# A change to a kernel

A Trainium2 kernel in raw Bass. Each change is traced through the code before it is run; then its result is given, and at the end why.

## The inputs

From the reference program:

~~~python
D_MODEL = 1024
BATCH = 1
SEQ = 128
DEPTH = 1
DEC_BATCH = 1
DEC_SEQ = 128
PAST_LEN = 128
GRID_W = 64
POOL_WIDTH = 512
POOL_GROUPS = 4
POOL_GROUP_DIM = POOL_WIDTH // POOL_GROUPS
POOL_WINDOWS = (2, 4, 8, 16)
RWKV_WIDTH = 512
RWKV_HEAD_SIZE = 64
RWKV_HEADS = RWKV_WIDTH // RWKV_HEAD_SIZE
DECAY_LORA = 64
AAA_LORA = 64
GATE_LORA = 128
N_EXPERTS = 32
TOP_K = 4
D_FF = 1024
SWIGLU_ALPHA = 1.702
SWIGLU_LIMIT = 7.0
RMS_EPS = 1e-6
GN_EPS = 1e-5 * RWKV_HEAD_SIZE
N_MOD = 6
OFF_R = POOL_WIDTH
OFF_MERGE = OFF_R + 3 * RWKV_WIDTH + 2 * DECAY_LORA + 2 * AAA_LORA + GATE_LORA
IN_COLS = OFF_MERGE + 2 * D_MODEL
SHIFT_COLS = OFF_MERGE - OFF_R
kernel_name = "pool_birwkv7_moe_prefix_dit"
~~~

The reference program's inputs, by name, type and shape:

~~~text
x_prompt: float32 [1, 128, 1024]
x_sample: float32 [1, 128, 1024]
state_fwd: float32 [1, 1, 8, 64, 64]
state_bwd: float32 [1, 1, 8, 64, 64]
c: float32 [1, 1024]
c_ctx: float32 [1024]
w_mod: float32 [1, 1024, 6144]
b_mod: float32 [1, 6144]
norm_mix_w: float32 [1, 1024]
w_in: float32 [1, 1024, 4480]
b_merge: float32 [1, 2048]
pool_w: float32 [1, 4, 128, 128]
pool_scale: float32 [1, 512]
w_pool_out: float32 [1, 512, 1024]
shift_mu: float32 [1, 1920]
decay_w0: float32 [1, 2, 512]
decay_w2: float32 [1, 2, 64, 512]
iclr_a0: float32 [1, 2, 512]
iclr_a2: float32 [1, 2, 64, 512]
gate_w2: float32 [1, 128, 512]
k_k: float32 [1, 512]
k_a: float32 [1, 512]
r_k: float32 [1, 8, 64]
ln_x_w: float32 [1, 512]
ln_x_b: float32 [1, 512]
w_rwkv_out: float32 [1, 512, 1024]
w_o: float32 [1, 1024, 1024]
norm_ffn_w: float32 [1, 1024]
router_w: float32 [1, 1024, 32]
router_b: float32 [1, 32]
expert_w_gu: float32 [1, 32, 1024, 2048]
expert_b_gu: float32 [1, 32, 2048]
expert_w_down: float32 [1, 32, 1024, 1024]
expert_b_down: float32 [1, 32, 1024]
norm_final_w: float32 [1024]
~~~

## The kernel

This version passes the check below. Parts that the changes do not touch are left out, as marked.

~~~python
import concourse.bass as bass
from concourse import mybir
from contextlib import ExitStack
F32 = mybir.dt.float32
I32 = mybir.dt.int32
U32 = mybir.dt.uint32
ALU = mybir.AluOpType
ACT = mybir.ActivationFunctionType
AX = mybir.AxisListType
P = 128
D = 1024
T = 128
NS = 2
TT = NS * T
KT = D // P
POOLW = 512
RW = 512
NT = RW // P
HS = 64
GRID_W = 64
RCOLS = 3 * RW + 3 * P
RTILES = RCOLS // P
OFF_M = POOLW + RCOLS
WINDOWS = (2, 4, 8, 16)
NE = 32
FF = 1024
SLOTS = 64
# ... lines 28 to 33 left out
GN_EPS = 1e-5 * HS
RING = 12
FRING = 8
CW = 2048
# ... lines 38 to 45 stand in the diff
MW = D // MG
ORDER = [12, 13, 14, 4, 5, 6, 7, 0, 1, 2, 3, 8, 9, 10, 11]
POS = {t: n for n, t in enumerate(ORDER)}
def front_chunks():
    out, at = [], {}
    def add(kind, i, slot):
        if kind == "A":
            out.append(("w_mod", 0, 2 * D, i, slot, ("moda_mm", i + 1)))
        elif kind == "B":
            out.append(("w_mod", D * (2 + i // MC), D, 2 * (i % MC), slot, ("modb_mm", i + 1)))
        elif kind == "R":
            n = 256 if i < RTILES // 2 else P
            done = max(POS[t] for t in (2 * i, 2 * i + 1) if t < RTILES) + 1
            out.append(("w_in", POOLW + 256 * i, n, 0, slot, ("proj_done", done)))
        elif kind == "P":
            out.append(("w_in", 256 * i, 256, 0, slot, ("pu_mm", i + 1)))
        elif kind == "M":
            out.append(("w_in", OFF_M + 256 * i, 256, 0, slot, ("merge_mm", 2 * i + 2)))
        elif kind == "PO":
            out.append(("w_pool_out", 512 * i, 512, 0, slot, ("pout_mm", 4 * i + 4)))
        elif kind == "RO":
            out.append(("w_rwkv_out", 512 * i, 512, 0, slot, ("rout_mm", 4 * i + 4)))
        else:
            out.append(("w_o", 256 * i, 256, 0, slot, ("wo_mm", 2 * i + 2)))
        at[kind, i] = len(out) - 1
    for i in range(8):
        add("A", i, i)
    for n, k in enumerate((("R", 6), ("R", 7), ("B", 0), ("R", 2), ("B", 1), ("B", 2), ("R", 3), ("B", 3), ("B", 4), ("R", 0),
# ... lines 74 to 79 left out
        add("B", i, i - 8)
    for i, slot in enumerate((2, 3, 4, 5, 6, 7, 6, 7)):
        add("M", i, slot)
# ... lines 83 to 89 stand in the diff
CHUNKS, AT = front_chunks()
NF = len(CHUNKS)
def slot_of(c):
# ... lines 93 to 97 left out
USE = [sum(slot_of(b) == slot_of(c) for b in range(c + 1)) for c in range(NF)]
FRONT_USES = [sum(slot_of(c) == s for c in range(NF)) for s in range(RING)]
def trunk_kernel(nc, A, O, scratch):
    ctx = ExitStack()
    sems = {}
    def S(name):
        if name not in sems:
            sems[name] = ctx.enter_context(nc.semaphore(name))
        return sems[name]
    def sb(name, shape, dt=F32):
        return ctx.enter_context(nc.sbuf_tensor(name, shape, dt))
    ring = sb("ring", [P, RING, CW])
    ident = sb("ident", [P, P])
    ones = sb("ones", [P, P])
    upp = sb("upp", [P, P])
# ... lines 113 to 122 stand in the diff
    eidx = sb("eidx", [P, P])
    iota3 = sb("iota3", [P, 3])
    thr3 = sb("thr3", [P, 3])
# ... lines 126 to 135 stand in the diff
    hsum = sb("hsum", [P, 32])
    epsr = sb("epsr", [P, 1])
    epsg = sb("epsg", [P, 1])
    moda = sb("moda", [P, 2, KT, NS])
    modb = sb("modb", [P, 4, KT, NS])
    modt = sb("modt", [P, 4, KT, NS])
    gcol = sb("gcol", [P, 4, NS, KT])
    grow = rows_a[0:4 * NS * KT, :]
# ... lines 144 to 150 stand in the diff
    bt = sb("bt", [P, 2, NS, NT, T])
    kt_ = sb("kt_", [P, 2, NS, NT, T])
    vt = sb("vt", [P, NS, RW])
    s0t = sb("s0t", [P, 2 * NT, HS])
    pms = sb("pms", [P, 2 * NT])
    fin = sb("fin", [P, 2, NT])
    gate = sb("gate", [P, NT, TT])
    corr = sb("corr", [P, NT, TT])
    pmT = sb("pmT", [P, 4, TT])
# ... lines 160 to 167 left out
    tri = em[:, 512:512 + 2 * (T + 1)].rearrange("p (d t) -> p d t", d=2)
    rawf = raw[:].rearrange("p c t -> p (c t)")
    so = spare[:].rearrange("p (c k) -> p c k", c=2 * NT)
    zs = rawf.rearrange("p (d i v) -> p d i v", d=2, i=2 * NT)
    us = pr[:, 8:12, :].rearrange("p c t -> p (c t)").rearrange("p (d q h v) -> p d q h v", d=2, q=NT, h=2)
    hst = corr[:, 0, :]
    mrow_a = corr[:].rearrange("p c t -> p (c t)")[:, 0:2 * MW].rearrange("p (g n) -> p g n", g=2)
# ... lines 175 to 179 left out
    pooled = ring[:, 11, 1024:2048].rearrange("p (g t) -> p g t", g=4)
    Um = ring[:, 8:10, :].rearrange("p g (m t) -> p (g m) t", m=16)
    Ym = ring[:, 0:2, :].rearrange("p g (m t) -> p (g m) t", m=16)
    YTm = ring[:, 4:6, :].rearrange("p g (m t) -> p (g m) t", m=16)
    Lf = ring[:, 10, 0:1024]
    Yl = ring[:, 10, 1024:2048]
    mt5 = ring[:, 11, :].rearrange("p (n q t) -> p n q t", n=8, q=NT)
# ... lines 187 to 190 left out
    def kqm(s, d):
        return ring[:, (6, 8)[s] + d, :].rearrange("p (h q k t) -> p h q k t", h=2, q=NT, k=2)
    def qbm(s):
        return ring[:, 10 + s, :].rearrange("p (d h q t) -> p d h q t", d=2, h=2, q=NT)
    xn = ring[:, 8, :].rearrange("p (s c) -> p s c", s=NS)
    junk = ring[:, 9, :].rearrange("p (s c) -> p s c", s=NS)
    bfin = raw[:].rearrange("p c t -> p (c t)").rearrange("p (d q t) -> p d q t", d=2, q=NT)
    bkt = pr[:, 0:8, :].rearrange("p c t -> p (c t)").rearrange("p (j d c) -> p j d c", j=2, d=2)
    area = qr[:].rearrange("p d s c k t -> p (d s c k t)")
    merge = ring[:, 2:4, :].rearrange("p g (m t) -> p (g m) t", m=KT)
    x2t = bt[:].rearrange("p d s c t -> p (d s c t)").rearrange("p (s c) -> p s c", s=NS)
    x1T = [(pmT, raw)[k // 4][:, k % 4, :] for k in range(KT)]
# ... lines 203 to 210 stand in the diff
    bdn = area[:, 512:1024]
    bdg = area[:, 3072:4096].rearrange("p (s n) -> p s n", s=NS)
    gt2 = [spare[:], poolw[:].rearrange("p g t -> p (g t)")]
    wfin = [s0t[:].rearrange("p i v -> p (i v)"), pband[:].rearrange("p g t -> p (g t)")]
    rtw = sb("rtw", [P, KT, NE])
    rtb = sb("rtb", [NE, 1])
    xg = gate[:].rearrange("p c t -> p (c t)")[:, 0:512].rearrange("p (k h s) -> p k h s", k=4, h=2)
    xgt = raw[:].rearrange("p c t -> p (c t)")[:, 0:512]
    quad = sb("quad", [P, NE])
# ... lines 220 to 233 stand in the diff
    idxf = sb("idxf", [P, NS, 8])
    tw = sb("tw", [P, NS, 4])
    twn = sb("twn", [P, NS, 4])
    sel = sb("sel", [P, NS, NE])
# ... lines 238 to 244 stand in the diff
    cnt = sb("cnt", [NE, 8])
    fl = sb("fl", [NE, 3])
    posc = sb("posc", [NE, 3])
    oh16 = sb("oh16", [NE, 3, EXTRA])
    e16 = sb("e16", [NE, 2, EXTRA])
    item = sb("item", [1, ITEMS + 1], I32)
    base = sb("base", [P, ITEMS])
# ... lines 252 to 262 stand in the diff
        n = CHUNKS[c][2]
        rt = min(KT, CW // n)
        return ring[:, slot_of(c), 0:rt * n].rearrange("p (k n) -> p k n", k=rt)
    def arrived(eng, c):
        eng.wait_ge(S(f"slot{slot_of(c)}_full"), 16 * USE[c])
    rwv = {n: A[n] for n in ("w_in", "w_mod", "w_pool_out", "w_rwkv_out", "w_o")}
# ... lines 269 to 274 left out
    AFTER = {n: i + 1 for names in (
        ("prmT", "xnT", "prbT", "pcnt", "gate0", "gate1", "s0", "norm", "inorm", "vt0", "vt1", "rk", "pooled", "mixed"),
        ("grow", "mean", "var", "istd", "shift", "shiftb", "logits", "sums", "rank", "count", "pos", "list")) for i, n in enumerate(names)}
    DONE = {n: i + 1 for i, n in enumerate(("shift", "rws", "sqsum", "r2", "sel", "top", "extra", "comb", "e16", "combT", "items"))}
# ... lines 279 to 281 left out
    def _(sp):
        sp.dma_start(x[:, 0, :], A["x_prompt"][0]).then_inc(S("x_in"), 16)
        sp.dma_start(x[:, 1, :], A["x_sample"][0]).then_inc(S("x_in"), 16)
        def rows(dst, at, ap, n, s):
            sp.dma_start(dst[at:at + n, :], ap).then_inc(S(s), 16)
# ... lines 287 to 294 left out
        def chunk(c):
            name, c0, n, r0 = CHUNKS[c][0:4]
            src = rwv[name][0].rearrange("(k p) n -> p k n", p=P)
            src = src[:, r0:min(r0 + CW // n, src.shape[1]), c0:c0 + n]
            sp.dma_start(ring_in(c), src).then_inc(S(f"slot{slot_of(c)}_full"), 16)
# ... lines 300 to 318 left out
        for d in range(2):
            sp.dma_start(w2[d][d * HS:(d + 1) * HS, :], A["decay_w2"][0, d]).then_inc(S("lora_in"), 16)
            sp.dma_start(a2[d][d * HS:(d + 1) * HS, :], A["iclr_a2"][0, d]).then_inc(S("lora_in"), 16)
        next_chunk(AT["R", 7])
        sp.dma_start(w0row, A["decay_w0"].to_broadcast([P, 2, RW])).then_inc(S("lora_in"), 16)
        sp.dma_start(gw2, A["gate_w2"][0]).then_inc(S("lora_in"), 16)
        for c in range(AT["R", 7] + 1, AT["R", 3] + 1):
            next_chunk(c)
        for d, n in enumerate(("state_fwd", "state_bwd")):
            for q in range(NT):
                sp.dma_start(s0raw[:, d, q, :].rearrange("v (h k) -> v h k", h=2),
                             A[n][0, 0, 2 * q:2 * q + 2].rearrange("h v k -> v h k")).then_inc(S("state_in"), 16)
        for c in range(AT["R", 3] + 1, AT["M", 0]):
            next_chunk(c)
        sp.dma_start(poolw[:], A["pool_w"][0].rearrange("g c d -> c g d")).then_inc(S("poolw_in"), 16)
        for c in range(AT["M", 0], AT["PO", 0]):
            next_chunk(c)
        sp.dma_start(rtw[:], A["router_w"][0].rearrange("(k p) e -> p k e", p=P)).then_inc(S("router_in"), 16)
        sp.dma_start(rtb[:], A["router_b"].rearrange("o e -> e o")).then_inc(S("router_in"), 16)
        def unit_src(e, u):
            if u < GU_UNITS:
                return A["expert_w_gu"][0][bass.ds(e, 1), 2 * P * u:2 * P * (u + 1), :].rearrange("o (p i) n -> p (o i n)", i=2)
            r = 4 * P * (u - GU_UNITS)
            return A["expert_w_down"][0][bass.ds(e, 1), r:r + 4 * P, :].rearrange("o (p i) n -> p (o i n)", i=4)
        def expert_unit(e, u):
            src = unit_src(e, u)
# ... lines 345 to 358 stand in the diff
        for c in (AT["PO", 0], AT["PO", 1], AT["RO", 0]):
            chunk(c)
        sp.wait_ge(S("u_mm"), 4)
        for i in range(2):
            chunk(AT["WO", i])
# ... lines 364 to 385 stand in the diff
        sp.wait_ge(S("late_dve"), DONE["r2"])
# ... lines 387 to 392 stand in the diff
            for u in range(NU):
                sp.wait_ge(S("chunk_used"), it * NU + (u + 1 - NU))
                expert_unit(e, u)
# ... lines 396 to 402 stand in the diff
            after(e - 1, ONCE[e], e + 1)
            after(e, others, e + 1)
# ... lines 405 to 411 stand in the diff
            expert(it, it)
        sp.wait_ge(S("late_dve"), DONE["items"])
        n_items = sp.value_load(item[0:1, ITEMS:ITEMS + 1], min_val=NE, max_val=NE + EXTRA)
        with sp.Fori(NE - 1, n_items) as it:
            expert(it, sp.value_load(item[0:1, bass.ds(it, 1)], min_val=0, max_val=NE - 1))
# ... lines 417 to 421 left out
    def _(pool):
# ... lines 423 to 431 left out
        def keep(dst, src, pattern, op, fill, b=0, cm=1):
            step(g.affine_select(out=dst, in_=src, compare_op=op, fill=fill, base=b, pattern=pattern,
# ... lines 434 to 479 left out
        def bonus(j):
            src = (bt, kt_)[j]
# ... lines 482 to 491 left out
        signal(g.memset(ring[:, 4:6, :], 0.0), "yz_ready", 2)
# ... lines 493 to 497 left out
        for h in range(2):
            r = slice(h * HS, (h + 1) * HS)
            signal(g.tensor_copy(s0p[r, :, h, :], s0t[r, :, :]), "s0p_ready", h + 1)
        pool.wait_ge(S("y_mm"), 2)
        for s in range(NS):
            pool.dma_start(gbc[:, s, :], scratch[0, s:s + 1, :].to_broadcast([P, D])).then_inc(S("gbc_in"), 16)
        for s in range(NS):
            pool.dma_start(scale2[:, s, :], scratch[2, s:s + 1, :].to_broadcast([P, D])).then_inc(S("mod_in"), 16)
        for s in range(NS):
            pool.dma_start(shift2[s], scratch[3, s:s + 1, :].to_broadcast([P, D])).then_inc(S("mod_in"), 16)
# ... lines 508 to 523 stand in the diff
        tr = nc.tensor.transpose
        pe.wait_ge(S("consts_ready"), IDENT)
        pe.wait_ge(S("rows_a_in"), 96)
        tr(banks[0][:, 0:96], rows_a[:], ident[0:96, 0:96]).then_inc(S("front_mm"), 1)
        for s in range(NS):
            pe.wait_ge(S("xn_ready"), s + 1)
            for k in range(KT):
                b = banks[1 + k // 2]
                last = tr(b[:, (k % 2) * TT + s * T:(k % 2) * TT + (s + 1) * T], xn[:, s, k * P:(k + 1) * P], ident[:])
        last.then_inc(S("front_mm"), 1)
        def mod_rows(kind, b, out, done):
            r = b % MC
            arrived(pe, AT[kind, b])
            w = ring_in(AT[kind, b])
            for k in range(2):
                for j in range(MG):
                    last = mm(out[32 * j:32 * (j + 1), :], cpad[:, 2 * r + k, :], w[:, k, j * MW:(j + 1) * MW],
# ... lines 541 to 547 left out
        for k in range(KT):
# ... lines 549 to 555 left out
            if k == 5:
                pe.wait_ge(S("rows_b_in"), 160)
                tr(banks[0][:, 128:183], rows_b[:], ident[0:55, 0:55]).then_inc(S("front_mm"), 1)
# ... lines 559 to 588 left out
        mm(banks[5][:, :], ones[:], pband[:].rearrange("p g t -> p (g t)"), start=True, stop=True).then_inc(S("front_mm"), 1)
# ... lines 590 to 677 left out
        def vt_turn():
            pe.wait_ge(S("umat_ev"), 8)
            pe.wait_ge(S("mix_done"), RTILES)
# ... lines 681 to 690 left out
        def pool_proj(c):
            pe.wait_ge(S("raw_copied"), RTILES)
# ... lines 693 to 818 left out
        LO, HI = slice(0, HS), slice(HS, P)
# ... lines 820 to 1000 left out
        branch("RO", kk, "rout_mm", range(KT))
        pe.wait_ge(S("late_dve"), DONE["shift"])
        mm(banks[7][:, NE:NE + NS * NE], ones[0:NE, :], lg[0:NE, :, :].rearrange("p s e -> p (s e)"), start=True, stop=True).then_inc(S("late_mm"), 1)
        def x1_turn(c):
            for s in range(NS):
                pe.wait_ge(S("wo_used"), 2 * c + s + 1)
                for k in (2 * c, 2 * c + 1):
                    last = tr(banks[6 + k % 2][:, s * T:(s + 1) * T], x[:, s, k * P:(k + 1) * P], ident[:])
            last.then_inc(S("x1t_mm"), 1)
        def logits(c):
            pe.wait_ge(S("x1a_ready"), c + 1)
            pe.wait_ge(S("x1d_ready"), c + 1)
            for k in (2 * c, 2 * c + 1):
                for s in range(NS):
                    last = mm(banks[4 + s][:, 0:NE], x1T[k][:, s * T:(s + 1) * T], rws[:, s, k, :], start=(k == 0), stop=(k == KT - 1))
            return last
        def start_sums(j):
            s, h = j // 2, j % 2
# ... lines 1019 to 1031 stand in the diff
                    x1_turn(c - 1)
            if c == 1:
                pe.wait_ge(S("late_dve"), DONE["rws"])
            if c:
# ... lines 1036 to 1048 left out
        def gather():
            for s in range(NS):
                for h in range(2):
                    last = mm(banks[6][h * SLOTS:(h + 1) * SLOTS, :], p2[:, s, 0:SLOTS], x2t[:, s, h * 512:(h + 1) * 512],
# ... lines 1053 to 1075 left out
        G, L, DN = banks[4], banks[5], banks[7]
# ... lines 1077 to 1088 left out
        def list_mm():
# ... lines 1090 to 1096 left out
            for s in range(NS):
                for h in range(2):
                    last = mm(banks[7][h * SLOTS:h * SLOTS + NE, 256 + s * T:256 + (s + 1) * T], comb[:, s, :], ident[:], start=True, stop=True)
            last.then_inc(S("late_mm"), 1)
        def down_bias():
            pe.wait_ge(S("late_dve"), DONE["combT"])
            for s in range(NS):
# ... lines 1104 to 1134 stand in the diff
            last.then_inc(S("g_mm"), 1)
            for u in range(at_once, GU_UNITS):
                up_part(u, L, 1, from_once if u in outside else from_ring).then_inc(S("chunk_used"), 1)
            pe.wait_ge(S("sel_ready"), it + 2)
            gather()
            pe.wait_ge(S("act_ready"), it + 1)
            for i in range(4):
                last = tr(G[:, i * P:(i + 1) * P], act_[:, i::4], ident[:])
            last.then_inc(S("actT_done"), 1)
            pe.wait_ge(S("pw_ready"), it + 1)
            for s in range(NS):
                last = tr(L[:, s * T:(s + 1) * T], pw[:, s, :], ident[:])
# ... lines 1147 to 1150 left out
            for u in range(DN_UNITS):
                if GU_UNITS + u in outside:
                    once_in(GU_UNITS + u)
                else:
                    unit_in(it, GU_UNITS + u, skipped)
                w = from_once if GU_UNITS + u in outside else from_ring
                if end:
                    if u == 0:
                        pe.wait_ge(S("pwt_ready"), it + 1)
# ... lines 1160 to 1173 stand in the diff
                pe.wait_ge(S("sele_ready"), it + 2)
                up_bias(L, 2)
                up_bias(G, 0).then_inc(S("sele_used"), 1)
            pe.wait_ge(S("pwt_ready"), it + 1)
            if end:
                for c in range(2):
                    cs = slice(256 * c, 256 * c + 256)
                    for s in range(NS):
                        pe.wait_ge(S("ysb_ready"), it * 4 - 2 * (NE - 1) + (2 * c + s + 1))
                        for h in range(2):
                            r = slice(h * SLOTS, (h + 1) * SLOTS)
                            last = mm(banks[2 * s + h][:, cs], pwt[r, s, :], ysb[s][r, cs], start=False, stop=True, skip_group_check=True)
# ... lines 1186 to 1188 left out
            else:
                next_bias()
                for s in range(NS):
                    pe.wait_ge(S("ysb_ready"), it * NS + (s + 1))
                    for h in range(2):
                        r = slice(h * SLOTS, (h + 1) * SLOTS)
                        last = mm(banks[2 * s + h][:, :], pwt[r, s, :], ysb[s][r, :], start=False, stop=True, skip_group_check=True)
                    last.then_inc(S(("scattered_ctx", "scattered_lat")[s]), 1)
        pe.wait_ge(S("slot1_full"), 16 * (FRONT_USES[1] + 1))
# ... lines 1198 to 1216 stand in the diff
        act.wait_ge(S("x_in"), 32)
        act.wait_ge(S("consts_ready"), IDENT)
        for s in range(NS):
            af(junk[:, s, :], x[:, s, :], ACT.Square, accum_out=stat[:, s:s + 1]).then_inc(S("sq_done"), 1)
        act.wait_ge(S("sq_done"), 2)
        af(stat[:, 2:4], stat[:, 0:2], ACT.Sqrt, bias=epsr[:], scale=1.0 / D).then_inc(S("rms1_ready"), 1)
        act.wait_ge(S("prm_ready"), 1)
        af(csig[:].rearrange("p s k -> p (s k)"), prm[:, 0:16], ACT.Sigmoid).then_inc(S("csig_ready"), 1)
# ... lines 1225 to 1229 left out
        for k in range(4):
            for s in range(NS):
                o = (k % 2) * TT + s * T
                last = af(hnT[:, k, s * T:(s + 1) * T], banks[1 + k // 2][:, o:o + T], ACT.Identity,
                          bias=moda[:, 0, k, s:s + 1], scale=moda[:, 1, k, s:s + 1])
            last.then_inc(S("hna_ready"), 1)
        def raw_out(n):
# ... lines 1237 to 1239 left out
            af(raw[:, n % 4, :], banks[n % 2][:, 0:TT], ACT.Copy).then_inc(S("raw_copied"), 1)
# ... lines 1241 to 1247 left out
        def merge_out(m):
# ... lines 1249 to 1251 left out
            af(merge[:, m, :], unit_bank(m), ACT.Sigmoid, bias=prm[:, 80 + m:81 + m]).then_inc(S("fill_used"), 1)
# ... lines 1253 to 1262 left out
        def gate_out(j):
            act.wait_ge(S("front_mm"), AFTER["gate0"] + j)
            af(gate[:, 2 * j:2 * j + 2, :].rearrange("p c t -> p (c t)"), banks[4 + j][:, :], ACT.Copy).then_inc(S("gate_ready"), 1)
# ... lines 1266 to 1279 left out
        af(pr[:, 12, :], pr[:, 12, :], ACT.Tanh).then_inc(S("th_ready"), 1)
        raw_out(2)
        act.wait_ge(S("mix_done"), POS[14] + 1)
        af(pr[:, 14, :], pr[:, 14, :], ACT.Sigmoid).then_inc(S("th_ready"), 1)
# ... lines 1284 to 1293 left out
        af(s0t[:].rearrange("p i v -> p (i v)"), banks[6][:, :], ACT.Copy).then_inc(S("s0_ready"), 1)
# ... lines 1295 to 1322 left out
        for s in range(NS):
            act.wait_ge(S("front_mm"), AFTER["vt0"] + s)
            af(vt[:, s, :], banks[6 + s][:, :], ACT.Copy).then_inc(S("vt_ready"), 1)
# ... lines 1326 to 1365 left out
        LO, HI = slice(0, HS), slice(HS, P)
# ... lines 1367 to 1369 left out
        def x6_out(s, d):
            act.wait_ge(S("x6_mm"), 2 * s + d + 1)
            ms_ = slice(16 * s + 8 * d, 16 * s + 8 * d + 8)
            if d == 0:
                dst, ps = YTm[LO, ms_, HI], banks[d][LO, :]
            else:
                dst, ps = Ym[HI, ms_, LO], banks[d][HI, :]
            af(dst, ps.rearrange("p (i t) -> p i t", i=2 * NT), ACT.Copy, scale=-1.0).then_inc(S("x6_ev"), 1)
# ... lines 1378 to 1423 left out
        def x1_out(c):
            act.wait_ge(S("x1t_mm"), c + 1)
            af(x1T[2 * c], banks[6][:, 0:TT], ACT.Copy).then_inc(S("x1a_ready"), 1)
# ... lines 1427 to 1433 stand in the diff
        act.wait_ge(S("late_dve"), DONE["sqsum"])
        af(stat[:, 6:8], stat[:, 4:6], ACT.Sqrt, bias=epsr[:], scale=1.0 / D).then_inc(S("rms2_ready"), 1)
        def gathered_out(n):
            act.wait_ge(S("gathered"), n)
            af(xgt, banks[6][:, :], ACT.Copy).then_inc(S("xgt_ready"), 1)
        def gather_turn_out(n):
            act.wait_ge(S("xgT_done"), n)
            af(xg.rearrange("p k h s -> p (k h s)"), banks[6][:, :], ACT.Copy).then_inc(S("xg_ready"), 1)
# ... lines 1442 to 1444 left out
        for j in range(2):
            act.wait_ge(S(("first_turn", "xgT_done")[j]), 1)
            af(xg[:, 2 * j:2 * j + 2, :, :].rearrange("p k h s -> p (k h s)"), banks[6 + j][:, 0:256],
# ... lines 1448 to 1452 left out
        def expert(it):
            act.wait_ge(S("g_ready"), it + 1)
            af(sgb, gsb, ACT.Sigmoid, scale=ALPHA).then_inc(S("sg_ready"), 1)
            gathered_out(it + 2)
            act.wait_ge(S("pwt_done"), it + 1)
            af(pwt.rearrange("p s t -> p (s t)"), banks[5][:, 0:TT], ACT.Copy).then_inc(S("pwt_ready"), 1)
            gather_turn_out(it + 2)
# ... lines 1460 to 1465 left out
        af(fstat[:, 2:4], stat[:, 6:8], ACT.Sqrt, bias=epsr[:], scale=1.0 / D).then_inc(S("sq_done"), 1)
        for s in range(NS):
            act.wait_ge(S(("scattered_ctx", "scattered_lat")[s]), n_items)
            af(hnT[:, 4 * s:4 * s + 4, :].rearrange("p k t -> p (k t)"), sums[:, 2 * s:2 * s + 2, :].rearrange("p b n -> p (b n)"), ACT.Square,
               accum_out=stat[:, s:s + 1]).then_inc(S("sq_done"), 1)
            act.wait_ge(S("sq_done"), 12 + s)
# ... lines 1472 to 1476 left out
    def _(dve):
        v = nc.vector
        MUL, ADD, SUB = ALU.mult, ALU.add, ALU.subtract
# ... lines 1480 to 1485 left out
        def own(ins):
            step(ins)
            sync()
# ... lines 1489 to 1495 left out
        v.tensor_copy(prm[:], banks[0][:, 0:96]).then_inc(S("prm_ready"), 1)
# ... lines 1497 to 1502 left out
        v.tensor_tensor(cpad[:, :, 0:NS].rearrange("p k s -> p s k"), prm[:, 0:16].rearrange("p (s k) -> p s k", s=NS), csig[:], MUL).then_inc(S("cpad_ready"), 1)
# ... lines 1504 to 1514 left out
        v.tensor_scalar(kam[:], prb[:, 31:35], -1.0, 1.0, MUL, ADD).then_inc(S("prb_ready"), 1)
# ... lines 1516 to 1521 left out
        v.scalar_tensor_tensor(moda[:, 1, :, :], moda[:, 1, :, :], 1.0, col(prm[:, 64:72], NS), ADD, MUL).then_inc(S("moda_ready"), 1)
# ... lines 1523 to 1534 left out
        v.tensor_scalar(tri[:, 1, 0:T], mqr[:, 1, 1, :], rowlo[:], -1.0, ADD, ADD).then_inc(S("tri_ready"), 1)
# ... lines 1536 to 1540 left out
        v.tensor_tensor(pband[:], pband[:], bc(ident[:], 4), SUB).then_inc(S("pband_ready"), 1)
# ... lines 1542 to 1573 left out
        for i in range(4):
            dve.wait_ge(S("z_done"), i % 2 + 1)
            v.tensor_tensor(sig[:, i // 2, i % 2, :], banks[4 + i][:, :], w0row[:, i // 2, :], ADD).then_inc(S("zb_ready"), 1)
# ... lines 1577 to 1582 left out
        v.tensor_tensor(corr[:], kk[:], kk[:], MUL).then_inc(S("ksq_ready"), 1)
# ... lines 1584 to 1691 left out
        def kq_state_out(s, d):
            n = 2 * s + d
            for p in range(2):
                dve.wait_ge(S("kq_mm"), 3 * n + p + 2)
                for h in range(2):
                    v.tensor_tensor(kqm(s, d)[:, h, 2 * p:2 * p + 2, :, :].rearrange("p q k t -> p q (k t)"),
                                    banks[4 + 2 * p + h][:].rearrange("p (q c) -> p q c", q=2),
                                    bc(mqr[:, d, :, :].rearrange("p k t -> p (k t)"), 2), MUL).then_inc(S("kq_ev"), 1)
        def y_out(s):
            dve.wait_ge(S("y_mm"), s + 1)
            v.tensor_tensor(kk[:, :, s * T:(s + 1) * T], banks[0][:].rearrange("p (q t) -> p q t", q=NT),
                            corr[:, :, s * T:(s + 1) * T], ADD).then_inc(S("y_evac"), 1)
# ... lines 1704 to 1728 left out
        v.tensor_tensor(raw[:], kk[:], kk[:], MUL).then_inc(S("ysq_ready"), 1)
        dve.wait_ge(S("gstd_ready"), 1)
        v.reciprocal(hst, hst).then_inc(S("istd_ready"), 1)
        def merge_pool(m):
            dve.wait_ge(S("pout_mm"), m + 1)
            v.tensor_tensor(ms[:, m, :], merge[:, m, :], banks[m % 4][:, 0:TT], MUL).then_inc(S("pout_used"), 1)
# ... lines 1735 to 1743 left out
        v.tensor_tensor(kk[:], kk[:], gate[:], MUL).then_inc(S("yn_ready"), 1)
# ... lines 1745 to 1753 left out
        for s in range(NS):
            last = v.tensor_tensor(rws[:, s, :, :], rtw[:], modb[:, 2, :, s].unsqueeze(2).to_broadcast([P, KT, NE]), MUL)
# ... lines 1756 to 1760 left out
        for m in range(KT):
            dve.wait_ge(S("rout_mm"), m + 1)
            own(v.tensor_tensor(gate[:, m % 4, :], merge[:, KT + m, :], banks[m % 4][:, 0:TT], MUL))
            v.tensor_tensor(ms[:, m, :], ms[:, m, :], gate[:, m % 4, :], ADD).then_inc(S("rout_used"), 1)
        dve.wait_ge(S("late_mm"), AFTER["shiftb"])
        step(v.tensor_copy(cst, banks[7][:, NE:NE + NS * NE].rearrange("p (s e) -> p s e", s=NS)))
# ... lines 1767 to 1769 left out
        def expert_row(e):
            v.tensor_copy(sele, quad[:, bass.ds(e, 1)].to_broadcast([P, SLOTS])).then_inc(S("sele_ready"), 1)
        expert_row(0)
        dve.wait_ge(S("gbc_in"), 32)
        for c in range(4):
            for s in range(NS):
# ... lines 1776 to 1783 stand in the diff
                dve.wait_ge(S("mod_in"), 64)
            if c < 3:
                last_of("wo_used", 2 * c + 2)
                for s in range(NS):
                    step(v.tensor_tensor(x2t[:, s, cs], x[:, s, cs], scale2[:, s, cs], MUL))
        x1_out(3)
        dve.wait_ge(S("sq_done"), 10)
        v.reduce_sum(stat[:, 4:6], sqp, axis=AX.X).then_inc(S("late_dve"), 1)
        last_of("wo_used", 8)
        for s in range(NS):
            step(v.tensor_tensor(x2t[:, s, cs], x[:, s, cs], scale2[:, s, cs], MUL))
# ... lines 1795 to 1798 left out
        def choose(n, e):
            for s in range(NS):
                last = v.tensor_scalar(p2[:, s, :], iota2[:], base[:, bass.ds(n, 1)], rank[:, s, bass.ds(e, 1)], ADD, ALU.is_equal)
            last.then_inc(S("sel_ready"), 1)
        dve.wait_ge(S("late_mm"), AFTER["logits"])
        for s in range(NS):
            step(v.scalar_tensor_tensor(lg[:, s, :], banks[4 + s][:, 0:NE], stat[:, 4 + s:5 + s], cst[:, s, :], MUL, ADD))
# ... lines 1806 to 1820 left out
        def x2_part(s, j):
            def part(ap):
                return ap.rearrange("p (h j n) -> p h j n", h=2, j=2)[:, :, j, :]
            v.scalar_tensor_tensor(part(x2t[:, s, :]), part(x2t[:, s, :]), stat[:, 4 + s:5 + s], part(shift2[s]), MUL, ADD).then_inc(S("x2_ready"), 1)
# ... lines 1825 to 1845 left out
        def expert(it, e, nxt, end=False):
            dve.wait_ge(S("sel_ready"), it + 1)
            for s in range(NS):
                last = v.tensor_scalar(pw[:, s, :], p2[:, s, :], comb[:, s, bass.ds(e, 1)], None, MUL)
            last.then_inc(S("pw_ready"), 1)
            dve.wait_ge(S("pw_ready"), it + 1)
            dve.wait_ge(S("gathered"), it + 1)
            choose(it + 1, nxt)
            dve.wait_ge(S("g_mm"), it + 1)
            v.tensor_scalar(gsb, banks[4][:, :], LIMIT, None, ALU.min).then_inc(S("g_ready"), 1)
            dve.wait_ge(S("g_ready"), it + 1)
            dve.wait_ge(S("sg_ready"), it + 1)
            v.tensor_tensor(sgb, gsb, sgb, MUL).then_inc(S("gl_done"), 1)
            dve.wait_ge(S("chunk_used"), it * NU + GU_UNITS)
            v.tensor_scalar(lcb, banks[5][:, :], LIMIT, -LIMIT, ALU.min, ALU.max).then_inc(S("lin_done"), 1)
            dve.wait_ge(S("lin_done"), it + 1)
            dve.wait_ge(S("gl_done"), it + 1)
            v.scalar_tensor_tensor(act_, lcb, 1.0, sgb, ADD, MUL).then_inc(S("act_ready"), 1)
            dve.wait_ge(S("actT_done"), it + 1)
            v.tensor_copy(actT.rearrange("p j h s -> p (j h s)"), banks[4][:, :]).then_inc(S("actT_ready"), 1)
            dve.wait_ge(S("sele_used"), it + 1)
            expert_row(nxt)
            if end:
                for c in range(2):
                    cs = slice(256 * c, 256 * c + 256)
                    if c:
                        dve.wait_ge(S("chunk_used"), it * NU + NU)
                    else:
                        dve.wait_ge(S("dn_half"), it - (NE - 2))
                    for s in range(NS):
                        v.tensor_tensor(ysb[s][:, cs], banks[(7, 5)[c]][:, 0:256], gt2[s][:, cs], MUL).then_inc(S("ysb_ready"), 1)
            else:
                dve.wait_ge(S("chunk_used"), it * NU + NU)
                v.tensor_tensor(ysb[0], banks[7][:, :], gt2[0], MUL).then_inc(S("ysb_ready"), 1)
                v.tensor_tensor(ysb[1], banks[7][:, :], gt2[1], MUL).then_inc(S("ysb_ready"), 1)
# ... lines 1881 to 1891 left out
        v.tensor_scalar(e16[:, 1, :], e16[:, 1, :], float(SLOTS), None, MUL).then_inc(S("late_dve"), 1)
# ... lines 1893 to 1914 left out
        dve.wait_ge(S("wfin_in"), 32)
        for s in range(NS):
            dve.wait_ge(S("rms3_ready"), s + 1)
            own(v.reciprocal(fstat[:, 2 + s:3 + s], fstat[:, 2 + s:3 + s]))
            for h in range(2):
                cs = slice(512 * h, 512 * h + 512)
                v.scalar_tensor_tensor(x[:, s, cs], banks[2 * s + h][:, :], fstat[:, 2 + s:3 + s], wfin[h], MUL, MUL).then_inc(S("out_ready"), 1)
# ... lines 1922 to 1927 left out
def kernel(**inputs):
# ... lines 1929 to 1932 left out
    arrays, A = {}, {}
    for name in _INS:
        a = np.ascontiguousarray(inputs[name])
        arrays[f"in_{name}"] = a
        A[name] = nc.dram_tensor(f"in_{name}", a.shape, mybir.dt.from_np(a.dtype), kind="ExternalInput").ap()
# ... lines 1938 to 1943 left out
~~~

## The check

Each version is built for the chip and then run in the instruction-level simulator with its race detector on. The run must end, and the outputs must be finite and agree with the reference within bounds. A version can fail by a data race, a semaphore race, a deadlock, NaN or inf, wrong values, a read of memory that it has not written, or a refusal by the build. The simulator fills memory that was never written with NaN and refuses most reads of bytes that still belong to an earlier tile.

## Change 1, to the kernel above

~~~diff
--- before.py
+++ after.py
@@ -38,8 +38,9 @@
 GU_UNITS = 4
 DN_UNITS = 2
 NU = GU_UNITS + DN_UNITS
-ONCE = {9: (2, 3), 22: (4, 5)}
-FIRST, SECOND = ONCE
+ONCE = {9: (2, 3), 14: (1,), 22: (4, 5)}
+FIRST, BETWEEN, SECOND = ONCE
+HALF = {BETWEEN: 0}
 MIDDLE = 17
 MC = 4
 MG = 4
@@ -83,7 +84,7 @@
     add("PO", 0, 6)
     add("PO", 1, 7)
     add("RO", 0, 10)
-    for i, slot in enumerate((0, 1, 0, 1)):
+    for i, slot in enumerate((0, 1, 0)):
         add("WO", i, slot)
     add("RO", 1, 8)
     return out, at
@@ -113,10 +114,10 @@
     mqr = sb("mqr", [P, 2, 2, P])
     poolw = sb("poolw", [P, 4, P])
     pband = sb("pband", [P, 4, P])
-    bones = sb("bones", [P, P])
-    spread = sb("spread", [P, P])
+    mats = sb("mats", [P, 4, P])
+    bones, spread, bmean = (mats[:, i, :] for i in range(3))
+    rows_b = mats[0:55, 3, :]
     spare = sb("spare", [P, 512])
-    bmean = sb("bmean", [P, P])
     rowlo = sb("rowlo", [P, 1])
     iotai = sb("iotai", [P, P], I32)
     iota2 = sb("iota2", [P, P])
@@ -126,10 +127,8 @@
     par4 = sb("par4", [P, 4])
     par2 = sb("par2", [P, 2])
     rows_a = sb("rows_a", [96, P])
-    rows_b = sb("rows_b", [55, P])
     prm = sb("prm", [P, 96])
     prb = sb("prb", [P, 55])
-    cpad = sb("cpad", [P, KT, 32])
     csig = sb("csig", [P, NS, KT])
     mu = sb("mu", [P, 7, RTILES])
     kam = sb("kam", [P, NT])
@@ -144,7 +143,9 @@
     x = sb("x", [P, NS, D])
     stat = sb("stat", [P, 8])
     hnT = sb("hnT", [P, KT, TT])
-    pr = sb("pr", [P, RTILES, TT])
+    prc = sb("prc", [P, RTILES + 1, TT])
+    pr = prc[:, 0:RTILES, :]
+    cpad = prc[:, RTILES, :].rearrange("p (k m) -> p k m", k=KT)
     raw = sb("raw", [P, 4, TT])
     kk = sb("kk", [P, NT, TT])
     qr = sb("qr", [P, 2, NS, NT, 2, T])
@@ -203,8 +204,8 @@
     sqp = fin[:]
     scale2 = area[:, 1024:3072].rearrange("p (s c) -> p s c", s=NS)
     shift2 = [area[:, 3072:4096], pr[:, 8:12, :].rearrange("p m t -> p (m t)")]
-    rws = pr[:, 12:14, :].rearrange("p m t -> p (m t)").rearrange("p (s k e) -> p s k e", s=NS, k=KT)
-    sqj = [(gate, kk)[i // 4][:, i % 4, :] for i in range(8)]
+    rws = corr[:, 2:4, :].rearrange("p m t -> p (m t)").rearrange("p (s k e) -> p s k e", s=NS, k=KT)
+    sqj = [vt[:, 0, 256 * i:256 * (i + 1)] for i in range(2)]
     ms = kt_[:].rearrange("p d s c t -> p (d s c t)").rearrange("p (m t) -> p m t", m=KT)
     gbc = pr[:, 0:8, :].rearrange("p m t -> p (m t)").rearrange("p (s c) -> p s c", s=NS)
     bgu = area[:, 0:512]
@@ -220,14 +221,15 @@
     gsb = gate[:].rearrange("p c t -> p (c t)")[:, 512:1024]
     sgb = corr[:].rearrange("p c t -> p (c t)")[:, 0:512]
     lcb = corr[:].rearrange("p c t -> p (c t)")[:, 512:1024]
-    act_ = pmT[:].rearrange("p c t -> p (c t)")[:, 0:512]
-    actT = pmT[:].rearrange("p c t -> p (c t)")[:, 512:1024].rearrange("p (j h s) -> p j h s", j=4, h=2)
-    ysb = [kk[:].rearrange("p c t -> p (c t)")[:, 0:512], raw[:].rearrange("p c t -> p (c t)")[:, 512:1024]]
+    act_ = lcb
+    actT = gsb.rearrange("p (j h s) -> p j h s", j=4, h=2)
+    ysb = [lcb, sgb]
+    wo3 = (gate, kk)
     combT = kk[:, 3, :].rearrange("p (s t) -> p s t", s=NS)
     pwt = kk[:].rearrange("p c t -> p (c t)")[:, 512:768].rearrange("p (i t) -> p i t", i=NS)
     p2 = vt[:, 0, 0:256].rearrange("p (i s) -> p i s", i=NS)
     pw = vt[:, 0, 256:512].rearrange("p (i s) -> p i s", i=NS)
-    sele = vt[:, 1, 0:SLOTS]
+    sele = prm[:, 0:SLOTS]
     lg = sb("lg", [P, NS, NE])
     top8 = sb("top8", [P, NS, 8])
     idx8 = sb("idx8", [P, NS, 8], U32)
@@ -238,7 +240,7 @@
     comb = sb("comb", [P, NS, NE])
     tick = sb("tick", [P, 1])
     rank = sb("rank", [P, NS, NE])
-    cst = vt[:, 1, SLOTS:SLOTS + NS * NE].rearrange("p (s e) -> p s e", s=NS)
+    cst = mu[:].rearrange("p a c -> p (a c)")[:, 0:NS * NE].rearrange("p (s e) -> p s e", s=NS)
     gf = gate[:].rearrange("p c t -> p (c t)")
     oh4 = gf[:, 512:768].rearrange("p (s j e) -> p s j e", s=NS, j=4)
     cw4 = gf[:, 768:1024].rearrange("p (s j e) -> p s j e", s=NS, j=4)
@@ -252,11 +254,16 @@
     fstat = sb("fstat", [P, 4])
     more = sb("more", [P, 2, CW])
     msf, x1f, prf, xf = (a[:].rearrange(r) for a, r in ((kt_, "p d s c t -> p (d s c t)"), (hnT, "p k t -> p (k t)"),
-                                                        (pr, "p c t -> p (c t)"), (x, "p s c -> p (s c)")))
-    once = {2: ((area[:, 1024:2048], area[:, 2048:3072]), (x1f[:, 0:1024], x1f[:, 1024:2048])),
-            3: ((area[:, 3072:4096], prf[:, 2048:3072]), (xf[:, 0:1024], xf[:, 1024:2048])),
-            4: ((msf[:, 0:1024], msf[:, 1024:2048]), (prf[:, 0:1024], prf[:, 1024:2048])),
-            5: ((more[:, 0, 0:1024], more[:, 0, 1024:2048]), (more[:, 1, 0:1024], more[:, 1, 1024:2048]))}
+                                                        (prc, "p c t -> p (c t)"), (x, "p s c -> p (s c)")))
+    kkf, rawf_, pmf = (a[:].rearrange("p c t -> p (c t)") for a in (kk, raw, pmT))
+    once = {(2, 0): [area[:, 1024:3072]], (2, 1): [x1f],
+            (3, 0): [area[:, 3072:4096], prf[:, 2048:3072]], (3, 1): [xf],
+            (4, 0): [msf], (4, 1): [prf[:, 0:CW]],
+            (5, 0): [more[:, 0, :]], (5, 1): [more[:, 1, :]],
+            (1, 0): [mqr[:].rearrange("p d k t -> p (d k t)"), s0t[:].rearrange("p i v -> p (i v)"),
+                     pband[:].rearrange("p g t -> p (g t)"), prf[:, 3072:3584]],
+            (1, 1): [area[:, 512:1024], prf[:, 3584:4096], vt[:, 1, :], mats[:].rearrange("p a t -> p (a t)")],
+            (0, 0): [kkf[:, 0:512], rawf_[:, 512:1024], pmf[:, 0:512], pmf[:, 512:1024]]}
     sums = ctx.enter_context(nc.psum_tensor("sums", [P, 4, 512], F32))
     banks = [sums[:, i, :] for i in range(4)] + [ctx.enter_context(nc.psum_tensor(f"bank{i}", [P, 512], F32)) for i in range(4, 8)]
     def ring_in(c):
@@ -345,14 +352,14 @@
             sp.dma_start(ring[:, 2 * u:2 * u + 2, :].rearrange("p g n -> p (g n)"), src).then_inc(S(f"slot{2 * u}_full"), 16)
         def first_half(u, i):
             sp.dma_start(ring[:, 2 * u + i, :], unit_src(0, u)[:, CW * i:CW * (i + 1)]).then_inc(S(f"slot{2 * u + i}_full"), 16)
+        def once_part(u, i, parts):
+            e = [e for e in ONCE if u in ONCE[e] or HALF.get(e) == u][0]
+            for n in parts:
+                dst = once[u, i][n]
+                w = CW // len(once[u, i])
+                sp.dma_start(dst, unit_src(e, u)[:, CW * i + w * n:CW * i + w * (n + 1)]).then_inc(S(f"slot{2 * u + 1}_full"), 16)
         def once_half(u, i):
-            src = unit_src(FIRST if u in ONCE[FIRST] else SECOND, u)
-            if u == 3 and i == 0:
-                for j in range(2):
-                    sp.dma_start(once[u][i][j], src[:, 1024 * j:1024 * (j + 1)]).then_inc(S(f"slot{2 * u + 1}_full"), 16)
-            else:
-                dst = {2: (area[:, 1024:3072], x1f), 3: (None, xf), 4: (msf, prf[:, 0:CW]), 5: (more[:, 0, :], more[:, 1, :])}[u][i]
-                sp.dma_start(dst, src[:, CW * i:CW * (i + 1)]).then_inc(S(f"slot{2 * u + 1}_full"), 16)
+            once_part(u, i, range(len(once[u, i])))
         once_half(5, 0)
         once_half(5, 1)
         sp.wait_ge(S("y_mm"), 1)
@@ -364,22 +371,27 @@
         expert_unit(0, 2)
         sp.wait_ge(S("y_mm"), 2)
         chunk(AT["RO", 1])
+        once_half(1, 0)
+        once_part(1, 1, range(3))
         sp.wait_ge(S("pout_mm"), 8)
+        once_part(1, 1, (3,))
         expert_unit(0, 3)
         sp.wait_ge(S("rout_mm"), 4)
         expert_unit(0, 5)
         sp.wait_ge(S("rout_mm"), 8)
         expert_unit(0, 4)
         sp.wait_ge(S("rout_used"), KT)
+        for k in range(2):
+            sp.dma_start(wo3[k][:], rwv["w_o"][0].rearrange("(k p) n -> p k n", p=P)[:, 4 * k:4 * k + 4, 768:1024]).then_inc(S("wo3_in"), 16)
         expert_unit(0, 1)
-        for i in range(2):
-            sp.wait_ge(S("wo_mm"), 2 * i + 2)
-            chunk(AT["WO", 2 + i])
+        sp.wait_ge(S("wo_mm"), 2)
+        chunk(AT["WO", 2])
         once_half(2, 1)
+        sp.wait_ge(S("wo_mm"), 4)
+        first_half(0, 1)
         sp.wait_ge(S("wo_mm"), 6)
         first_half(0, 0)
         sp.wait_ge(S("wo_mm"), 8)
-        first_half(0, 1)
         once_half(4, 0)
         sp.wait_ge(S("wo_used"), 8)
         once_half(4, 1)
@@ -387,6 +399,7 @@
         once_half(2, 0)
         sp.wait_ge(S("late_mm"), AFTER["sums"])
         once_half(3, 1)
+        once_half(0, 0)
         sp.wait_ge(S("x2_ready"), 4)
         once_half(3, 0)
         def expert(it, e):
@@ -396,7 +409,10 @@
         def after(e, units, of):
             for u in units:
                 sp.wait_ge(S("chunk_used"), NU * e + u + 1)
-                expert_unit(of, u)
+                if HALF.get(of) == u:
+                    sp.dma_start(ring[:, 2 * u + 1, :], unit_src(of, u)[:, CW:2 * CW]).then_inc(S(f"slot{2 * u}_full"), 16)
+                else:
+                    expert_unit(of, u)
         def around(e):
             others = [u for u in range(NU) if u not in ONCE[e]]
             after(e - 1, others, e)
@@ -405,7 +421,10 @@
         with sp.Fori(1, FIRST) as it:
             expert(it, it)
         around(FIRST)
-        with sp.Fori(FIRST + 2, SECOND) as it:
+        with sp.Fori(FIRST + 2, BETWEEN) as it:
+            expert(it, it)
+        around(BETWEEN)
+        with sp.Fori(BETWEEN + 2, SECOND) as it:
             expert(it, it)
         around(SECOND)
         with sp.Fori(SECOND + 2, NE - 1) as it:
@@ -508,16 +527,17 @@
         for h in range(2):
             pool.dma_start(gt2[1][h * SLOTS:(h + 1) * SLOTS, :],
                            scratch[1, 1:2, h * 512:(h + 1) * 512].to_broadcast([SLOTS, 512])).then_inc(S("gt2_in"), 16)
-        for h in range(2):
-            pool.dma_start(wfin[h], A["norm_final_w"].rearrange("(a n) -> a n", a=1)[:, h * 512:(h + 1) * 512].to_broadcast([P, 512])).then_inc(S("wfin_in"), 16)
         pool.wait_ge(S("stored"), 64)
         for h in range(2):
             pool.dma_start(gt2[0][h * SLOTS:(h + 1) * SLOTS, :],
                            scratch[1, 0:1, h * 512:(h + 1) * 512].to_broadcast([SLOTS, 512])).then_inc(S("gt2_in"), 16)
         for r in range(4):
             pool.dma_start(bgu[r * NE:(r + 1) * NE, :], A["expert_b_gu"][0][:, r * 512:(r + 1) * 512]).then_inc(S("bgu_in"), 16)
+        pool.wait_ge(S("chunk_used"), NU * BETWEEN + 2)
         for r in range(4):
             pool.dma_start(bdn[r * NE:(r + 1) * NE, :], A["expert_b_down"][0][:, (r // 2) * 512:(r // 2 + 1) * 512]).then_inc(S("bdn_in"), 16)
+        for h in range(2):
+            pool.dma_start(wfin[h], A["norm_final_w"].rearrange("(a n) -> a n", a=1)[:, h * 512:(h + 1) * 512].to_broadcast([P, 512])).then_inc(S("wfin_in"), 16)
     @block.tensor
     def _(pe):
         mm = nc.tensor.matmul
@@ -1019,13 +1039,16 @@
             return mm(banks[j][:, :], ident[:], x[:, s, h * 512:(h + 1) * 512], start=True, stop=True)
         pe.wait_ge(S("rout_used"), KT)
         for c in range(4):
-            arrived(pe, AT["WO", c])
+            if c < 3:
+                arrived(pe, AT["WO", c])
+            else:
+                pe.wait_ge(S("wo3_in"), 32)
             for s in range(NS):
                 n = 2 * c + s
                 if n >= 2:
                     pe.wait_ge(S("wo_used"), n - 1)
                 for k in range(KT):
-                    last = mm(banks[1 + 2 * (n % 2)][:, 0:256], ms[:, k, s * T:(s + 1) * T], ring_in(AT["WO", c])[:, k, :],
+                    last = mm(banks[1 + 2 * (n % 2)][:, 0:256], ms[:, k, s * T:(s + 1) * T], ring_in(AT["WO", c])[:, k, :] if c < 3 else wo3[k // 4][:, k % 4, :],
                               start=(k == 0), stop=(k == KT - 1))
                 last.then_inc(S("wo_mm"), 1)
                 if c and s == 0:
@@ -1104,31 +1127,36 @@
                 for h in range(2):
                     r = slice(h * SLOTS, h * SLOTS + NE)
                     mm(banks[2 * s + h][:, :], combT[r, s, :], bdg[r, s, :], start=False, stop=True, skip_group_check=True)
-        def from_ring(u, i, j):
-            return ring[:, 2 * u + i, 1024 * j:1024 * (j + 1)]
-        def from_once(u, i, j):
-            return once[u][i][j]
+        def from_ring(u, i, j, h):
+            return ring[:, 2 * u + i, 1024 * j + 512 * h:1024 * j + 512 * (h + 1)]
+        def from_once(u, i, j, h):
+            if (u, i) not in once:
+                return from_ring(u, i, j, h)
+            parts = once[u, i]
+            w = CW // len(parts)
+            at = 1024 * j + 512 * h
+            return parts[at // w][:, at % w:at % w + 512]
         def up_part(u, b, j, w):
             for i in range(2):
                 for h in range(2):
-                    last = mm(b[h * SLOTS:(h + 1) * SLOTS, :], xg[:, 2 * (u % 2) + i, u // 2, :], w(u, i, j)[:, h * 512:(h + 1) * 512],
+                    last = mm(b[h * SLOTS:(h + 1) * SLOTS, :], xg[:, 2 * (u % 2) + i, u // 2, :], w(u, i, j, h),
                               start=False, stop=(u == GU_UNITS - 1 and i == 1))
             return last
         def unit_in(it, u, skipped):
             pe.wait_ge(S(f"slot{2 * u}_full"), it * 16 + 16 * (FRONT_USES[2 * u] + 1 - (u in skipped)))
         def once_in(u):
-            pe.wait_ge(S(f"slot{2 * u + 1}_full"), 16 * (FRONT_USES[2 * u + 1] + (3 if u == 3 else 2)))
-        def expert(it, skipped, outside=(), end=False):
+            pe.wait_ge(S(f"slot{2 * u + 1}_full"), 16 * (FRONT_USES[2 * u + 1] + (u == 0) + sum(len(once[c]) for c in once if c[0] == u)))
+        def expert(it, skipped, outside=(), half=None, end=False):
             at_once = GU_UNITS - 1 if end else 2
             pe.wait_ge(S("xg_ready"), it + 1)
             for u in range(GU_UNITS):
-                if u in outside:
+                if u in outside or u == half:
                     once_in(u)
-                else:
+                if u not in outside:
                     unit_in(it, u, skipped)
                 if u == 1:
                     pe.wait_ge(S("xg_rest"), 1)
-                w = from_once if u in outside else from_ring
+                w = from_once if u in outside or u == half else from_ring
                 last = up_part(u, G, 0, w)
                 if u < at_once:
                     up_part(u, L, 1, w).then_inc(S("chunk_used"), 1)
@@ -1160,14 +1188,14 @@
                     for c, i in ([(c, i) for i in range(4) for c in range(2)] if u == 0 else [(c, i) for c in range(2) for i in range(4)]):
                         for h in range(2):
                             last = mm((DN, L)[c][h * SLOTS:(h + 1) * SLOTS, 0:256], actT[:, i, u, :],
-                                      w(GU_UNITS + u, i // 2, i % 2)[:, h * 512 + 256 * c:h * 512 + 256 * (c + 1)],
+                                      w(GU_UNITS + u, i // 2, i % 2, h)[:, 256 * c:256 * (c + 1)],
                                       start=(u == 0 and i == 0), stop=(u == DN_UNITS - 1 and i == 3))
                         if u and c == 0 and i == 3:
                             last.then_inc(S("dn_half"), 1)
                 else:
                     for i in range(4):
                         for h in range(2):
-                            last = mm(DN[h * SLOTS:(h + 1) * SLOTS, :], actT[:, i, u, :], w(GU_UNITS + u, i // 2, i % 2)[:, h * 512:(h + 1) * 512],
+                            last = mm(DN[h * SLOTS:(h + 1) * SLOTS, :], actT[:, i, u, :], w(GU_UNITS + u, i // 2, i % 2, h),
                                       start=(u == 0 and i == 0), stop=(u == DN_UNITS - 1 and i == 3))
                 last.then_inc(S("chunk_used"), 1)
             def next_bias():
@@ -1198,19 +1226,22 @@
         with pe.Fori(0, FIRST) as it:
             expert(it, ())
         expert(FIRST, (), ONCE[FIRST])
-        with pe.Fori(FIRST + 1, MIDDLE) as it:
+        with pe.Fori(FIRST + 1, BETWEEN) as it:
             expert(it, ONCE[FIRST])
+        expert(BETWEEN, ONCE[FIRST], ONCE[BETWEEN], HALF[BETWEEN])
+        with pe.Fori(BETWEEN + 1, MIDDLE) as it:
+            expert(it, ONCE[FIRST] + ONCE[BETWEEN])
         list_mm()
         down_bias()
         with pe.Fori(MIDDLE, SECOND) as it:
-            expert(it, ONCE[FIRST])
-        expert(SECOND, ONCE[FIRST], ONCE[SECOND])
+            expert(it, ONCE[FIRST] + ONCE[BETWEEN])
+        expert(SECOND, ONCE[FIRST] + ONCE[BETWEEN], ONCE[SECOND])
         with pe.Fori(SECOND + 1, NE - 1) as it:
-            expert(it, ONCE[FIRST] + ONCE[SECOND])
+            expert(it, ONCE[FIRST] + ONCE[BETWEEN] + ONCE[SECOND])
         pe.wait_ge(S("late_dve"), DONE["items"])
         n_items = pe.value_load(item[0:1, ITEMS:ITEMS + 1], min_val=NE, max_val=NE + EXTRA)
         with pe.Fori(NE - 1, n_items) as it:
-            expert(it, ONCE[FIRST] + ONCE[SECOND], end=True)
+            expert(it, ONCE[FIRST] + ONCE[BETWEEN] + ONCE[SECOND], end=True)
     @block.scalar
     def _(act):
         af = nc.scalar.activation
@@ -1427,7 +1458,8 @@
         for n in range(8):
             c, s = n // 2, n % 2
             act.wait_ge(S("wo_used"), n + 1)
-            af(sqj[n], x[:, s, 256 * c:256 * (c + 1)], ACT.Square, accum_out=sqp[:, s, c:c + 1]).then_inc(S("sq_done"), 1)
+            act.wait_ge(S("sq_done"), n + 2)
+            af(sqj[n % 2], x[:, s, 256 * c:256 * (c + 1)], ACT.Square, accum_out=sqp[:, s, c:c + 1]).then_inc(S("sq_done"), 1)
             if c and s == 0:
                 x1_out(c - 1)
         x1_out(3)
@@ -1776,8 +1808,8 @@
                 i = 2 * c + s
                 dve.wait_ge(S("wo_mm"), i + 1)
                 cs = slice(256 * c, 256 * c + 256)
-                own(v.tensor_tensor(corr[:, i % 4, :], banks[1 + 2 * (i % 2)][:, 0:256], gbc[:, s, cs], MUL))
-                v.tensor_tensor(x[:, s, cs], x[:, s, cs], corr[:, i % 4, :], ADD).then_inc(S("wo_used"), 1)
+                own(v.tensor_tensor(corr[:, i % 2, :], banks[1 + 2 * (i % 2)][:, 0:256], gbc[:, s, cs], MUL))
+                v.tensor_tensor(x[:, s, cs], x[:, s, cs], corr[:, i % 2, :], ADD).then_inc(S("wo_used"), 1)
                 if c and s == 0:
                     x1_out(c - 1)
             if c == 0:
~~~

### Trace

1. Hunks in order.
 - `ONCE` gains `14: (1,)`; `HALF = {14: 0}`.
 - Front chunks: WO has three entries, slots 0, 1, 0, so slot 1 gets one use fewer.
 - `bones`, `spread`, `bmean`, `rows_b` move into `mats`; `cpad` becomes tile 15 of `prc`.
 - `rws` moves to `corr[:, 2:4]`, `sqj` to `vt[:, 0]`, `sele` to `prm`, `cst` to `mu`; `act_`, `actT`, `ysb` move to the halves of `corr` and `gate`.
 - `once` is keyed by (u, i), with new entries for (1,0), (1,1) and (0,0).
 - SP: `once_part`, WO 3 loaded into `gate`/`kk` on `wo3_in`, `first_half` order swapped, `once_half(0, 0)` added, `after` with a half load, loops split at 14.
 - Pool: `bdn` and `wfin` loads wait for `chunk_used`.
 - PE: `wo3`, `from_once` by part, `once_in` count, `half`, split loops.
 - ACT: `sq_done` wait. DVE: `corr[:, i % 2]`.

2. Shapes. `cpad` is 8 x 32 = 256 columns, one tile of `prc`. `prf` has 4096 columns, so 3584:4096 is tiles 14 and 15. The (1,0) parts are mqr 2*2*128 = 512, s0t 8*64 = 512, pband 512 and prf 512: CW // 4 = 512, matching. The (1,1) parts are 512 each, `mats` 4*128 included. The (0,0) parts are 512 each. In `from_once`, at = 1024j + 512h; with w = 2048 the part is 0, with w = 1024 it is part j at offset 512h, with w = 512 it is part 2j+h. All are correct. The new matmul moving operand is 512 columns, or 256 in `end`, which is legal.

3. Does the WO rearrangement overwrite anything unread? WO 0 and WO 1 sit in slots 0 and 1. WO 2 goes to slot 0 after `wo_mm` 2, when n = 0, 1 are done. `first_half(0, 1)` fills slot 1 after `wo_mm` 4, when n = 2, 3 are done. `first_half(0, 0)` fills slot 0 after 6. WO 3 goes to `gate` and `kk` after `rout_used` KT; DVE's last read of `gate` carries that increment, and the RO matmuls on `kk` precede it through `rout_mm`. PE waits `wo3_in` 32, the total of its two DMAs. Closed.

4. `corr`: products use tiles 0 and 1, `rws` tiles 2 and 3. Product i = 2 reuses tile 0 after the add of i = 0, and `own` of product 1 has waited for a later instruction on DVE's strict FIFO. ACT first writes `sgb` (tiles 0 and 1) after `g_ready`, and DVE first writes `lcb` (tiles 2 and 3) after `chunk_used`, long after the logits matmuls read `rws`. `hst` and `mrow_a` stay in tiles 0 and 1. No overlap remains.

5. `sqj` alternates two 256-column pieces. Before n, ACT waits `sq_done` n + 2; n = 0 needs 2, already given, and n = 7 needs 9, given by n = 6. No deadlock. `p2` and `pw` overlay the pieces, but DVE passes `sq_done` 10 before it reaches `choose`. `sele` covers prm 0:64; the printed late read is column 80 onward. `cst` needs 64 of mu's 105 columns; mu's readers are left out.

6. Expert buffers. `act_` is written over `lcb` elementwise. `actT` over `gsb` comes after `sgb` was made and after `actT_done`. `ysb` over `lcb`/`sgb` comes after the down matmuls, hence after `act_` was transposed. In trip it+1, ACT writes `sgb` after `g_ready`, which needs `g_mm` it+2, issued by PE after the scatter matmuls of trip it; matmuls complete in program order. `lcb` waits for a still later `chunk_used`. Closed.

7. New once destinations. (1,0) and the first three of (1,1) are filled after `y_mm` 2; qr, mqr, s0t and vt have fed the y matmuls by then. The last reads of `pr` 14, `cpad` and `pband` lie in omitted lines. `mats` waits `pout_mm` 8; where the normalisation matmuls with `spread` or `bmean` stand against the PO branch is left out, so nothing is claimed. (0,0) covers kk 0:512, raw 512:1024 and pmT after `late_mm` sums, when x1T has been read and `wo3` is finished; `pwt`, `combT` and `xgt` lie elsewhere.

8. Loop by hand around 14. SP: `around(9)`, Fori 11..13, then `after(13, [0,2,3,4,5], 14)`. For u = 0 it loads only `ring[:, 1]`, incrementing slot0_full by 16. Then `after(14, (1,), 15)` waits 84 + 2 = 86 and loads unit 1 of 15. Then the others of 15, Fori 16..21. PE: 10..13, 14, 15..16, 17..21, 22. At 14, u = 0 waits both `once_in(0)` and slot0_full 14*16 + 16(F0+1); u = 1 waits `once_in(1)` only. At 15, unit 1 waits 15*16 + 16*F2, one load fewer as loaded. Pool's wait of 86 is met by the u = 1 L part, after the reads of area 512:1024, s0t and pband. Consistent, no cycle.

9. Semaphore counts of `once_in`. Slot 3: eight parts, 16(F3 + 8). Slot 7: three, the former 3. Slot 1: 16(F1 + 1 + 4), where the +1 is `first_half(0, 1)`. The totals are right.

10. Slot 1 has a second wait: before the loops, PE has `pe.wait_ge(S("slot1_full"), 16 * (FRONT_USES[1] + 1))`, which guards expert 0's half in `ring[:, 1]`. Can other increments meet it? After `first_half(0, 1)`, SP now also issues `once_half(0, 0)`, four DMAs with 64 more increments on `slot1_full`. Its only gates are `late_dve` r2, `late_mm` sums and earlier ones. The sums matmuls belong to the section before the expert loops, while the slot1_full wait stands directly before `with pe.Fori(0, FIRST)`. SP is therefore not held until PE has passed that wait.

11. Does anything else order `first_half(0, 1)`'s landing before those four? SP issues it after `wo_mm` 4 and never waits for its completion; no other printed wait names slot1_full at that count. Both run from SP's queue, but the Trainium skill's page "DMA: Bandwidth & Descriptors" says completion is not FIFO per issuing engine, and that two in-flight DMAs sharing a semaphore let a later one's early increments fill an earlier one's count. With base 16*F1, the target +16 can be met by, say, 12 from the first half and 4 from a kk part. Expert 0 then may read `ring[:, 1]` before it has landed.

12. Do the other once semaphores share this? Slot 3, 5, 7, 9 and 11 waits beyond the front chunks are printed only in `once_in`, which takes the total. `x_in` 32, `wo3_in` 32 and `wfin_in` 32 are totals as well. Slot 1 alone has a partial wait with unordered later increments.

13. Weighing. The arithmetic, the loops and the buffer moves trace clean where printed. The structural fault is the slot1_full wait, which increments of `once_half(0, 0)` can satisfy, on any schedule as far as proven order goes. A late reader of `mats` or `pr` is only possible and unseen. The expected failure is a semaphore race on slot1_full; the remaining chance is that the detector treats the long-issued first half as settled.

Verdict before the run: it fails with a semaphore race (chance of passing: 22 in 100).

### Result

The version failed with a semaphore race.

~~~text
SemaphoreRace: PE (I-2416) waits for semaphore $103 slot1_full >= 112, which can be met by SP (I-197) (incremented it to 112) and also by SP (I-211) (incremented it to 176): on hardware the wait may pass after either.
~~~

## Trying a fix

Steps 10 and 11 found it: SP (I-197), incrementing to 112, fits `first_half(0, 1)`; SP (I-211), to 176, fits the last of the four `once_half(0, 0)` parts. The repair must order those parts after the half's completion; an SP wait supplies that without new counts.

~~~diff
--- before.py
+++ after.py
@@ -400,4 +400,5 @@
         sp.wait_ge(S("late_mm"), AFTER["sums"])
         once_half(3, 1)
+        sp.wait_ge(S("slot1_full"), 16 * (FRONT_USES[1] + 1))
         once_half(0, 0)
         sp.wait_ge(S("x2_ready"), 4)
~~~

The four increments now come after every increment that PE's wait for 112 counts, so they cannot stand in for one. SP issued `first_half(0, 1)` earlier, so its new wait needs nothing from later in its own stream and cannot deadlock; `once_in(0)` keeps its total. The remaining risk is a fault hidden so far, such as a left-out reader of `mats` or `pr` overtaken by a unit 1 load. That seems less likely than a clean run. Chance of passing: 80 in 100.

The patched version passed the check.

The run confirms that the parts of `once_half(0, 0)`, once ordered behind the first half, no longer race; the patched version was not run on a chip. The patch cures the fault and keeps every part of the change. It gives up an overlap: SP holds these loads, and whatever it issues after them, until the first half has landed. The "must" written before the run was too strict: the four loads could also be ordered after PE's own wait, and a semaphore of their own would mend the race without that hold.

## Why change 1 failed

The deciding rule is settled from the check: an increment that a wait did not count, and that could stand in for one that it counted, is safe only when it is ordered after that wait or after the increments that the wait counted. Before the change WO 3 still used slot 1 and no once unit 0 existed, so `FRONT_USES[1]` was 7 and the wait stood at 128, the semaphore's last value, which needed every increment. By "DMA: Bandwidth & Descriptors" PE could pass this wait on a chip too before the first half had landed.

The trace in hindsight. The verdict before the run was right. Steps 10 and 11 decided it, and they hold; step 9's total is still the one that `once_in` uses. Step 8 misread one call: `around` runs `after(e - 1, ONCE[e], e + 1)`, which for 14 is `after(13, (1,), 15)` and waits for 78 + 2 = 80, not 86. At 80 PE has finished unit 1 of expert 13 in the ring, and expert 14 takes its unit 1 from `once`, so the load is still safe. Step 10 placed the sums matmuls before the expert loops partly from left-out lines. Step 5 on readers of `mu`, and step 7 on `mats`, `cpad`, `pband` and the y matmuls, also rested on left-out lines. The patched version keeps those placements unchanged, so its pass settles these doubts for this check only.

To carry over. When a change adds increments to a semaphore that has a waiter at a lower count, check that the code orders them after that wait, or after every increment that the wait counts; correct totals at the last wait do not protect the earlier one.
